# A change to a kernel

A Trainium2 kernel in raw Bass. Each change is traced through the code before it is run; then its result is given, and at the end why.

## The inputs

From the reference program:

~~~python
D_MODEL = 1024
BATCH = 1
SEQ = 256
DEPTH = 2
N_A = DEPTH // 2
N_B = DEPTH - N_A
CONV_W = 3
D_FF = 2816
N_HEADS = 16
N_KV_GROUPS = 4
HPG = N_HEADS // N_KV_GROUPS
HEAD_DIM = 64
CMP_LEN = 32
CMP_STRIDE = 16
CMP_HIDDEN = 128
SLC_LEN = 64
N_SEL = 16
WINDOW = 512
Q_BLOCK = 128
BAND = WINDOW + Q_BLOCK
N_BUCKETS = 32
MAX_DISTANCE = 128
N_KV_SLOTS = 6
EPS = 1e-6
NEG = -1e30
kernel_name = 'yoco_shortconv_nsa_hybrid'
_drawn_inputs = setup_inputs
def setup_inputs(seed: int = 0) -> dict:
    key = jax.random.key(seed)
    k = jax.random.split(key, 20)
    def nrm(kk, shape, scale):
        return jax.random.normal(kk, shape, jnp.float32) * scale
    def gain(kk, shape):
        return 1.0 + 0.02 * jax.random.normal(kk, shape, jnp.float32)
    d, f, hd = D_MODEL, D_FF, N_HEADS * HEAD_DIM
    return {
        'x': nrm(k[0], (BATCH, SEQ, d), 1.0),
        'mix_norm': gain(k[1], (DEPTH, d)),
        'a_w_in': nrm(k[2], (N_A, d, 3 * d), d ** -0.5),
        'a_conv': nrm(k[3], (N_A, CONV_W, d), CONV_W ** -0.5),
        'a_w_out': nrm(k[4], (N_A, d, d), d ** -0.5),
        'ffn_norm': gain(k[5], (DEPTH, d)),
        'ffn_up': nrm(k[6], (DEPTH, d, 2 * f), d ** -0.5),
        'ffn_conv': nrm(k[7], (DEPTH, CONV_W, 2 * f), CONV_W ** -0.5),
        'ffn_down': nrm(k[8], (DEPTH, f, d), f ** -0.5),
        'kv_norm': gain(k[9], (d,)),
        'w_kv': nrm(k[10], (d, N_KV_SLOTS * N_KV_GROUPS * HEAD_DIM), d ** -0.5),
        'cmp_pe': nrm(k[11], (2, CMP_LEN, HEAD_DIM), 0.1),
        'cmp_w1': nrm(k[12], (2, CMP_LEN * HEAD_DIM, CMP_HIDDEN), (CMP_LEN * HEAD_DIM) ** -0.5),
        'cmp_b1': nrm(k[13], (2, CMP_HIDDEN), 0.02),
        'cmp_w2': nrm(k[14], (2, CMP_HIDDEN, HEAD_DIM), CMP_HIDDEN ** -0.5),
        'b_w_qg': nrm(k[15], (N_B, d, hd + 3 * N_HEADS), d ** -0.5),
        'b_w_o': nrm(k[16], (N_B, hd, d), hd ** -0.5),
        'rel_bias': nrm(k[17], (N_BUCKETS, N_HEADS), 0.5),
        'final_norm': gain(k[18], (d,)),
    }
def setup_inputs(seed=0):
    import zlib
    import numpy as np
    out = dict(_drawn_inputs(seed))
    spreads = {}
    factors = {'ffn_norm': 3.358, 'kv_norm': 8.0, 'cmp_pe': 11.04, 'cmp_b1': 47.85, 'final_norm': 8.418}
    for name, (base, spread) in spreads.items():
        noise = np.random.default_rng([zlib.crc32(name.encode()), seed]).standard_normal(out[name].shape)
        drawn = base * np.exp(spread * noise) if base else spread * noise
        out[name] = jnp.asarray(drawn.astype(out[name].dtype))
    for name, factor in factors.items():
        out[name] = (out[name] * factor).astype(out[name].dtype)
    return out
~~~

## The kernel

This version passes the check below. Parts that the changes do not touch are left out, as marked.

~~~python
import math
from contextlib import ExitStack
import numpy as np
import concourse.bass as bass
from concourse import mybir
ALU = mybir.AluOpType
ACT = mybir.ActivationFunctionType
F32 = mybir.dt.float32
F32R = mybir.dt.float32r
P = 128
D = 1024
T = 256
KT = D // P
F = 2816
FU = F // P
AU = D // P
HEADS = 16
GROUPS = 4
HPG = HEADS // GROUPS
HD = 64
CL, CS = 32, 16
NC = (T - CL) // CS + 1
BUCKETS = 32
MAXD = 128
EPS = 1e-6
NEG = -1e30
PW = 1024
PAR = {}
_at = 0
for _name, _n in (("gains", 6 * KT), ("a_taps", 3 * AU), ("f_taps", 2 * 2 * FU * 3), ("pe", 2 * 16),
                  ("b1", 2), ("w2", 2 * HD)):
    PAR[_name] = _at
    _at += _n
NPAR = _at
GAIN = {"mix0": 0, "ffn0": 1, "kv": 2, "mix1": 3, "ffn1": 4, "final": 5}
B_ORDER = ([("cmp", t) for t in range(4)] + [("key", t) for t in range(4)] + [("val", t) for t in range(4)]
           + [("w1", 0), ("gate", 0), ("w1", 1), ("q", 0), ("w1", 2), ("q", 1), ("w1", 3)] + [("q", t) for t in range(2, 8)]
           + [("o", t) for t in range(8)])
NB = len(B_ORDER)
UP_SLOTS, DOWN_SLOTS = 6, 3
AHEAD = 6
WARM = 18
O_FIRST = B_ORDER.index(("o", 0))
Q_BEFORE = 5
Q_ROUND = {1: 5, 4: 6, 7: 7}
O_ROUND = {HEADS: (0, 1), HEADS + 1: (2, 3)}
def q_index(t):
    return B_ORDER.index(("q", t))
NC0 = (P - CL) // CS + 1
def plan_pieces():
    order = [("a", "up", u, c) for u in range(AU) for c in range(3)]
    order += [("f0", "up", u, c) for u in range(FU) for c in range(2)]
    order += [("b", "up", b, 0) for b in range(NB)]
    order += [("f1", "up", u, c) for u in range(FU) for c in range(2)]
    downs = [("a", "down", u, 0) for u in range(AU)] + [("f0", "down", u, 0) for u in range(FU)]
    downs += [("f1", "down", u, 0) for u in range(FU)]
    table = {}
    for keys in (order, downs):
        used, turns = {}, {}
        for n, key in enumerate(keys):
            st, kind, u, c = key
            if kind == "up":
                slot = {"a": 3 * (u % 2) + c, "b": (u + 2) % 6}.get(st, 2 * (u % 3) + c)
            else:
                slot = UP_SLOTS + (u % 3 if st != "a" else {AU - 2: 2, AU - 1: 0}.get(u, u % 2))
            turns[slot] = turns.get(slot, 0) + 1
            table[key] = dict(n=n, slot=slot, turn=turns[slot], prev=used.get(slot))
            used[slot] = n
    return table
def bucket_of(dist):
    half = BUCKETS // 2
    if dist < half:
        return dist
    large = half + int(np.float32(np.log(np.float32(dist) / np.float32(half))) / np.float32(math.log(MAXD / half))
                       * np.float32(BUCKETS - half))
    return min(large, BUCKETS - 1)
def one_hot_of_distances():
    hot = np.zeros((BUCKETS + 1, 512), np.float32)
    for m in range(511):
        hot[bucket_of(255 - m) if m <= 255 else BUCKETS, m] = 1.0
    return hot
def build(nc, xT, par, hot, rel, a_up, a_down, f_up, f_down, b_up, b_down, scratch, out):
    piece = plan_pieces()
    ctx = ExitStack()
    with ctx:
        def sb(name, shape, dt=F32):
            return ctx.enter_context(nc.sbuf_tensor(name, shape, dt))
        def sem(name):
            return ctx.enter_context(nc.semaphore(name))
        x = sb("x", [P, KT, T])
        gx = sb("gx", [P, 2, KT * T], F32R)
        gx_hi, gx_lo = (gx[:, n, :].rearrange("p (k t) -> p k t", k=KT) for n in range(2))
        gq_hi = sb("gq_hi", [P, KT, T], F32R)
        gq_lo = sb("gq_lo", [P, KT, T], F32R)
        w_hi = sb("w_hi", [P, UP_SLOTS + DOWN_SLOTS, PW], F32R)
        w_lo = sb("w_lo", [P, UP_SLOTS + DOWN_SLOTS, PW], F32R)
        staged = sb("staged", [P, UP_SLOTS + 1, PW])
        bias = sb("bias", [P, HEADS, T])
        y = sb("y", [P, 2, 16 * 4 * NC], F32R)
        y_hi, y_lo = y[:, 0, :], y[:, 1, :]
        params = sb("params", [P, NPAR])
        rstd = sb("rstd", [P, T])
        sumsq = sb("sumsq", [P, 2, T])
        ones = sb("ones", [P, P])
        ident = sb("ident", [P, P])
        eps = sb("eps", [P, 1])
        vc = sb("vc", [NC, GROUPS * HD])
        WORK = 8576
        work = sb("work", [P, WORK])
        def part(at, n, rows=P):
            return work[0:rows, at:at + n]
        shifted = part(0, 3 * 2 * 258).rearrange("p (r c t) -> p r c t", r=3, c=2)
        conv = part(1548, 3 * 2 * T).rearrange("p (r c t) -> p r c t", r=3, c=2)
        squares = part(3084, 1024).rearrange("p (b n) -> p b n", b=2)
        deviation = part(4108, T)
        squares_end = [part(3084 + 512 * b, 512) for b in range(4)]
        hot_sb = part(4400, 512, BUCKETS + 1)
        table_sb = part(5424, HEADS, BUCKETS + 1)
        rows_sb = part(5440, 384, HEADS)
        rstd2 = part(5840, T)
        tokens = part(0, 2048).rearrange("p (j g t) -> p j g t", j=2, g=GROUPS)
        block_in = part(2048, 16 * 4 * NC)
        gelu = part(3008, 5 * 120).rearrange("p (k n) -> p k n", k=5)
        gateT = part(3616, T, 3 * HEADS)
        NS = 800
        soft = part(0, 3 * NS).rearrange("p (r n) -> p r n", r=3)
        probsT = part(3 * NS, 2 * 1024).rearrange("p (r n) -> p r n", r=2)
        Q0 = 3 * NS + 2048
        qT = part(Q0, 8 * T).rearrange("p (i t) -> p i t", i=8)
        keysT = part(Q0 + 2048, 2 * (NC + 2 * T)).rearrange("p (a n) -> p a n", a=2)
        vals = part(Q0 + 2048 + 2 * (NC + 2 * T), 2 * 512).rearrange("p (k n) -> p k n", k=2)
        assert Q0 + 3072 + 2 * (NC + 2 * T) <= WORK
        stats = sb("stats", [P, 3, 18])
        gate = sb("gate", [P, 2, 3 * HEADS])
        rowmask = sb("rowmask", [P, 1])
        rstd_t = sb("rstd_t", [P, 4])
        tiny = sb("tiny", [P, 12])
        bank = [ctx.enter_context(nc.psum_tensor(f"bank{i}", [P, 512], F32)) for i in range(8)]
        landed = [sem(f"landed{s}") for s in range(UP_SLOTS + 1)]
        x_landed = [sem(f"x_landed{b}") for b in range(4)]
        par_landed, hot_landed, bias_landed = sem("par_landed"), sem("hot_landed"), sem("bias_landed")
        hi_up, lo_up, used_up = sem("hi_up"), sem("lo_up"), sem("used_up")
        hi_down, lo_down, used_down = sem("hi_down"), sem("lo_down"), sem("used_down")
        scaled, tapped, convolved, silued, y_done, y_hi_done, y_lo_done = (
            {s: sem(f"{n}_{s}") for s in ("a", "f0", "f1")}
            for n in ("scaled", "tapped", "convolved", "silued", "y_done", "y_hi_done", "y_lo_done"))
        acc_done, x_new = sem("acc_done"), sem("x_new")
        gx_hi_done, gx_lo_done = sem("gx_hi_done"), sem("gx_lo_done")
        gq_hi_done, gq_lo_done = sem("gq_hi_done"), sem("gq_lo_done")
        squared, summed, norm_summed = sem("squared"), sem("summed"), sem("norm_summed")
        deviated, rstd_done, padded = sem("deviated"), sem("rstd_done"), sem("padded")
        consts_done, table_done, rows_done, rows_copied = sem("consts_done"), sem("table_done"), sem("rows_done"), sem("rows_copied")
        rows_stored = sem("rows_stored")
        b_evacuated, tokens_shifted, block_done = sem("b_evacuated"), sem("tokens_shifted"), sem("block_done")
        block_hi_done, block_lo_done = sem("block_hi_done"), sem("block_lo_done")
        vals_done, gate_read, gate_exp, gate_turned, gate_step, gate_done = (
            sem("vals_done"), sem("gate_read"), sem("gate_exp"), sem("gate_turned"), sem("gate_step"), sem("gate_done"))
        pre_gelu, gelu_step, gelu_tanh, hidden_done = sem("pre_gelu"), sem("gelu_step"), sem("gelu_tanh"), sem("hidden_done")
        cmp_mm, cmp_done = sem("cmp_mm"), sem("cmp_done")
        scored, biased, exped = sem("scored"), sem("biased"), sem("exped")
        recipd, weighted, normed, normed_far = sem("recipd"), sem("weighted"), sem("normed"), sem("normed_far")
        turned0, turned1, probs0, probs1 = sem("turned0"), sem("turned1"), sem("probs0"), sem("probs1")
        headed, o_hi_done, o_lo_done = sem("headed"), sem("o_hi_done"), sem("o_lo_done")
        zeroed = sem("zeroed")
        x_gained, x_far_gained = sem("x_gained"), sem("x_far_gained")
        out_done, out_far_done, stored = sem("out_done"), sem("out_far_done"), sem("stored")
        NORM = {"a": 0, "f0": 1, "b": 2, "f1": 3, "end": 4}
        GAIN_OF = {"a": "mix0", "f0": "ffn0", "b": "kv", "f1": "ffn1"}
        LAST_PIECE = {"f0": (used_down, piece[("a", "down", AU - 1, 0)]["n"]), "b": (used_down, piece[("f0", "down", FU - 1, 0)]["n"]),
                      "f1": (used_up, piece[("b", "up", NB - 1, 0)]["n"]), "end": (used_down, piece[("f1", "down", FU - 1, 0)]["n"])}
        RSTD_AT = {"a": 2, "f0": 3, "b": 5, "f1": 6, "end": 7}
        def looped(i):
            return not isinstance(i, int)
        ROUNDS = 6
        def gain(name, kt):
            at = PAR["gains"] + GAIN[name] * KT + kt
            return params[:, at:at + 1]
        def tap(st, c, i, k, ring, which):
            if st == "a":
                at = PAR["a_taps"] + 3 * k + which + 3 * ring * i
            else:
                at = PAR["f_taps"] + 3 * ((int(st[1]) * 2 + c) * FU + k) + which + 3 * ring * i
            return params[:, bass.ds(at, 1)]
        def gains_end(eng, queue, tiles, done):
            for kt in tiles:
                queue.wait_ge(squared, 4 * NORM["end"] + kt // 2 + 1)
                eng.tensor_scalar(x[:, kt, :], x[:, kt, :], gain("final", kt), None, ALU.mult).then_inc(done, 1)
        def piece_of(st, kind, k, c):
            return piece[(st, kind, k, c)]
        def before(q, st, kind):
            if st[0] == "f" and kind == "down":
                return max(-1 if q["prev"] is None else q["prev"], q["n"] - DOWN_SLOTS)
            return q["prev"]
        def stride(st, kind):
            return {"a": {"up": 6, "down": 2}}.get(st, {"up": 6, "down": 3})[kind]
        blocks = [y[:], gx[:, :, 0:16 * 4 * NC]]
        hidden = [bank[6], bank[3]]
        def pair_bank(b):
            return bank[b // 2 % 3][:, b % 2 * T:(b % 2 + 1) * T]
        ACC = {"a": 4, "f0": 4, "b": 0, "f1": 0}
        UP = {"a": 0, "f0": 0, "f1": 4}
        NORM_BANK = {"a": 3, "f0": 3, "b": 3, "f1": 7, "end": 7}
        ACC_BEFORE = {"f0": ACC["a"], "b": ACC["f0"], "f1": ACC["b"], "end": ACC["f1"]}
        def q_bank(t):
            return bank[{0: 1, 1: 0, 2: 2}.get(t, 7)][:, 0:T]
        block = ctx.enter_context(nc.Block())
        @block.sync
        def _(sp):
            def load(st, kind, k, c, i=0):
                q = piece_of(st, kind, k, c)
                move = stride(st, kind) * i
                ring = 2 if st == "a" else 3
                s = min(q["slot"], UP_SLOTS)
                if kind == "up":
                    if q["prev"] is not None:
                        sp.wait_ge(lo_up, q["prev"] + 1 + move)
                elif q["n"] > 0 or looped(i):
                    sp.wait_ge(lo_down, q["n"] + move)
                unit = k + ring * i
                if st == "a":
                    src = a_up[unit, c] if kind == "up" else a_down[unit]
                elif st == "b":
                    src = b_up[k] if k < O_FIRST else b_down[k - O_FIRST]
                else:
                    src = f_up[int(st[1]), unit, c] if kind == "up" else f_down[int(st[1]), unit]
                n = 8 * 3 * HEADS if st == "b" and B_ORDER[k][0] == "gate" else PW
                sp.dma_start(staged[:, s, 0:n], src[:, 0:n]).then_inc(landed[s], 16)
            def ups(st, k, i=0):
                for c in range(3 if st == "a" else 2):
                    load(st, "up", k, c, i)
            def b_pieces(first, last):
                for b in range(first, last):
                    load("b", "up", b, 0)
            def x_tiles(b):
                sp.dma_start(x[:, 2 * b:2 * b + 2, :], xT[:, 2 * b:2 * b + 2, :]).then_inc(x_landed[b], 16)
            x_tiles(0)
            sp.dma_start(params[:], par).then_inc(par_landed, 16)
            x_tiles(1)
            load("a", "up", 0, 0)
            x_tiles(2)
            x_tiles(3)
            load("a", "up", 0, 1)
            load("a", "up", 0, 2)
            sp.dma_start(hot_sb, hot).then_inc(hot_landed, 16)
            sp.dma_start(table_sb[0:BUCKETS, :], rel).then_inc(hot_landed, 16)
            ups("a", 1)
# ... lines 247 to 291 left out
            def norm(st):
                k = NORM[st]
                for b in range(1, 3):
                    pool.wait_ge(squared, 4 * k + b + 1)
                    if b > 1:
                        pool.wait_ge(summed, 2 * k + 1)
                    total = sumsq[:].rearrange("p h t -> p (h t)")
                    nc.gpsimd.tensor_tensor(total, total, squares[:, b % 2, :], ALU.add).then_inc(summed, 1)
            def pads(n):
                nc.gpsimd.memset(shifted[:, :, :, 0:2], 0.0).then_inc(padded, 1)
            def rest(st, kind, k, c):
                q = piece_of(st, kind, k, c)
                hi, lo = (hi_up, lo_up) if kind == "up" else (hi_down, lo_down)
                pool.wait_ge(hi, q["n"] + 1)
                pool.wait_ge(lo, q["n"])
                nc.gpsimd.tensor_tensor(w_lo[:, q["slot"], :], staged[:, min(q["slot"], UP_SLOTS), :],
                                        w_hi[:, q["slot"], :].bitcast(F32), ALU.subtract).then_inc(lo, 1)
# ... lines 309 to 353 left out
        def _(act):
            preloads = []
            def preload(func):
                n = len(preloads)
                preloads.append(func)
                nc.scalar.activation(tiny[:, n:n + 1], eps[:], func)
# ... lines 360 to 375 left out
            def norm(st, between=(), meanwhile=()):
                k = NORM[st]
                def leads(b):
                    for kt in (2 * b, 2 * b + 1):
                        nc.scalar.activation(gx_hi[:, kt, :], x[:, kt, :], ACT.Copy,
                                             scale=gain(GAIN_OF[st], kt)).then_inc(gx_hi_done, 1)
                if st == "a":
                    act.wait_ge(par_landed, 16)
                    for b in range(4):
                        act.wait_ge(x_landed[b], 16)
                        leads(b)
                        if b == 1:
                            lead("a", "up", 0, 0)
                    for q in between:
                        lead(*q)
                if st == "end":
                    preload(ACT.Sqrt)
                for b in range(4):
                    if st != "a":
                        act.wait_ge(x_new, 4 * (k - 1) + b + 1)
                    if st not in ("a", "end"):
                        leads(b)
                    if st == "end":
                        dst = squares_end[b]
                    elif b == 0:
                        dst = sumsq[:].rearrange("p h t -> p (h t)")
                    else:
                        if b == 3:
                            act.wait_ge(summed, 2 * k + 1)
                        dst = squares[:, b % 2, :]
                    nc.scalar.activation(dst, x[:, 2 * b:2 * b + 2, :].rearrange("p k t -> p (k t)"),
                                         ACT.Square).then_inc(squared, 1)
                if st != "end":
                    preload(ACT.Sqrt)
                for q in meanwhile:
                    lead(*q)
                act.wait_ge(norm_summed, k + 1)
                q = nc.scalar.activation(deviation, bank[NORM_BANK[st]][:, 0:T], ACT.Sqrt, bias=eps[:], scale=1.0 / D)
                if st == "b":
                    q = nc.scalar.activation(rstd_t[:, 2:4], bank[NORM_BANK[st]][:, T:T + 2], ACT.Sqrt, bias=eps[:], scale=1.0 / D)
                q.then_inc(deviated, 1)
                if st[0] == "f":
                    preload(ACT.Silu)
# ... lines 419 to 443 left out
            def stage(st, nxt):
                if st == "a":
                    step(st, 0, AHEAD_A(0))
                    step(st, 1, AHEAD_A(1))
                    with act.Fori(0, 2) as i:
                        for k in (2, 3):
                            step(st, k, AHEAD_A(k, i), i)
                    step(st, AU - 2, ([("a", "down", AU - 2, 0)] + nxt[0:1], nxt[1:2], nxt[2:3] + [("a", "down", AU - 1, 0)]))
                    step(st, AU - 1, ([], [], nxt[3:]))
                else:
                    step(st, 0, ([], [], [(st, "down", 1, 0)]))
                    with act.Fori(0, ROUNDS) as i:
                        for k in (1, 2, 3):
                            step(st, k, AHEAD_F(st, k, i), i)
                    early, middle, late = AHEAD_F(st, FU - 3)
                    step(st, FU - 3, (early, middle, late + nxt[0:1]))
                    step(st, FU - 2, (nxt[1:2], nxt[2:3], [(st, "down", FU - 1, 0)]))
                    step(st, FU - 1, ([], [], nxt[3:]))
# ... lines 462 to 468 left out
            UB = piece[("b", "up", 0, 0)]["n"]
# ... lines 470 to 494 left out
            for e in range(HEADS + 4):
# ... lines 496 to 508 left out
                if 2 <= e < HEADS + 2:
# ... lines 510 to 513 left out
                    nc.scalar.activation(probsT[:, h % 2, 0:512], bank[4][:], ACT.Copy).then_inc(probs0, 1)
                if e in Q_ROUND:
                    lead("b", "up", q_index(Q_ROUND[e]) + AHEAD, 0)
            for q in WHILE_O:
                lead(*q)
# ... lines 519 to 522 left out
        def _(dve):
            def rest(st, kind, k, c, i=0):
                q = piece_of(st, kind, k, c)
                move = stride(st, kind) * i
                s = min(q["slot"], UP_SLOTS)
                hi, lo = (hi_up, lo_up) if kind == "up" else (hi_down, lo_down)
                dve.wait_ge(hi, q["n"] + 1 + move)
                if (st, kind, k, c) in AFTER_POOL and not looped(i):
                    dve.wait_ge(lo, q["n"])
                n = 8 * 3 * HEADS if st == "b" and B_ORDER[k][0] == "gate" else PW
                nc.vector.tensor_tensor(w_lo[:, q["slot"], 0:n], staged[:, s, 0:n], w_hi[:, q["slot"], 0:n].bitcast(F32),
                                        ALU.subtract).then_inc(lo, 1)
            def norm(st, between=(), meanwhile=()):
                k = NORM[st]
                def residual(b):
                    if b < 3:
                        dve.wait_ge(acc_done, 3 * (k - 1) + b + 1)
                    else:
                        done, n = LAST_PIECE[st]
                        dve.wait_ge(done, n + 1)
                    xb = x[:, 2 * b:2 * b + 2, :].rearrange("p k t -> p (k t)")
                    nc.vector.tensor_tensor(xb, xb, bank[ACC_BEFORE[st] + b][:], ALU.add).then_inc(x_new, 1)
                if st != "a":
                    residual(0)
                    residual(1)
                for b in range(4):
                    if st != "end":
                        for kt in (2 * b, 2 * b + 1):
                            dve.wait_ge(gx_hi_done, 8 * k + kt + 1)
                            if st == "a":
                                dve.wait_ge(par_landed, 16)
                                dve.wait_ge(x_landed[b], 16)
                            nc.vector.scalar_tensor_tensor(gx_lo[:, kt, :], x[:, kt, :], gain(GAIN_OF[st], kt),
                                                           gx_hi[:, kt, :].bitcast(F32), ALU.mult, ALU.subtract).then_inc(gx_lo_done, 1)
                    if st == "a" and b == 1:
                        rest("a", "up", 0, 0)
                    if st != "a" and b < 2:
                        residual(b + 2)
                if st == "end":
                    gains_end(nc.vector, dve, range(KT - 2), x_gained)
                for q in (*between, *meanwhile):
                    rest(*q)
                dve.wait_ge(deviated, k + 1)
                nc.vector.reciprocal(rstd[:], deviation).then_inc(rstd_done, 1)
                if st == "a":
                    dve.wait_ge(rstd_done, 1)
                    nc.vector.tensor_tensor(rstd2, rstd[:], rstd[:], ALU.mult).then_inc(rstd_done, 1)
                elif st == "b":
                    nc.vector.reciprocal(rstd_t[:, 0:2], rstd_t[:, 2:4]).then_inc(rstd_done, 1)
                dve.wait_ge(rstd_done, RSTD_AT[st])
# ... lines 573 to 615 left out
            def stage(st, nxt):
                if st == "a":
                    step(st, 0, AHEAD_A(0))
                    step(st, 1, AHEAD_A(1))
                    with dve.Fori(0, 2) as i:
                        for k in (2, 3):
                            step(st, k, AHEAD_A(k, i), i)
                    step(st, AU - 2, ([("a", "down", AU - 2, 0)] + nxt[0:1], nxt[1:2], nxt[2:3]))
                    step(st, AU - 1, NOTHING)
                else:
                    step(st, 0, ([], [], [(st, "down", 1, 0)]))
                    with dve.Fori(0, ROUNDS) as i:
                        for k in (1, 2, 3):
                            step(st, k, AHEAD_F(st, k, i), i)
                    early, middle, late = AHEAD_F(st, FU - 3)
                    step(st, FU - 3, (early, middle, late + nxt[0:1]))
                    step(st, FU - 2, (nxt[1:2], nxt[2:3], []))
                    step(st, FU - 1, NOTHING)
# ... lines 634 to 642 left out
            UB = piece[("b", "up", 0, 0)]["n"]
            def query(t):
                dve.wait_ge(used_up, UB + q_index(t) + 1)
                nc.vector.scalar_tensor_tensor(backwards(qT[:, t, :]), q_bank(t).rearrange("p (k t) -> p k t", k=2), HD ** -0.5,
                                               rstd[:].rearrange("p (k t) -> p k t", k=2), ALU.mult, ALU.mult).then_inc(b_evacuated, 1)
# ... lines 648 to 713 left out
            for e in range(HEADS + 4):
                if e < HEADS:
# ... lines 716 to 730 left out
                    q.then_inc(biased, 1)
                if e - 1 in Q_ROUND:
                    query(Q_ROUND[e - 1])
                    rest("b", "up", q_index(Q_ROUND[e - 1]) + AHEAD, 0)
                if e >= 5 and e % 2 == 1:
                    i = (e - 5) // 2
# ... lines 737 to 773 left out
        def _(pe):
            def three(out_ap, whi, wlo, xhi, xlo, start, stop):
                nc.tensor.matmul(out_ap, whi, xhi, start=start, stop=False, skip_group_check=True)
                nc.tensor.matmul(out_ap, whi, xlo, start=False, stop=False, skip_group_check=True)
                return nc.tensor.matmul(out_ap, wlo, xhi, start=False, stop=stop, skip_group_check=True)
            def product(q, dst, xh, xl, first, move=0, fresh=None, hi_sem=None):
                s = q["slot"]
                pe.wait_ge(lo_up, q["n"] + 1 + move)
                for kt in range(KT):
                    if fresh is not None:
                        pe.wait_ge(fresh, hi_sem + kt + 1)
                    mm = three(dst, w_hi[:, s, kt * P:kt * P + P], w_lo[:, s, kt * P:kt * P + P],
                               xh[:, kt, :], xl[:, kt, :], first and kt == 0, kt == KT - 1)
                mm.then_inc(used_up, 1)
            def up_place(st, k, c):
                if st == "a":
                    b, half = 2 * (k % 2) + c // 2, c % 2
                else:
                    b, half = UP[st] + k % 3, c
                return bank[b][:, half * T:(half + 1) * T], half == 0
            def up(st, k, i=0):
                fresh = (gx_lo_done, 8 * NORM[st]) if k == 0 else (None, None)
                ring = 2 if st == "a" else 3
                if k >= ring:
                    pe.wait_ge(scaled[st], k - ring + 1 + ring * i)
                move = stride(st, "up") * i
                for c in range(3 if st == "a" else 2):
                    dst, first = up_place(st, k, c)
                    product(piece_of(st, "up", k, c), dst, gx_hi, gx_lo, first, move, *fresh)
# ... lines 803 to 815 left out
            def share(acc, first, last, s, yh, yl):
                for m in range(KT):
                    mm = three(bank[acc + m // 2][:, (m % 2) * T:(m % 2 + 1) * T], w_hi[:, s, m * P:m * P + P],
                               w_lo[:, s, m * P:m * P + P], yh, yl, first and m % 2 == 0, last)
                    if last and m in (1, 3, 5):
                        mm.then_inc(acc_done, 1)
                return mm
            def down(st, k, i=0):
                ring = 2 if st == "a" else 3
                r = k % ring
                q = piece_of(st, "down", k, 0)
                pe.wait_ge(y_lo_done[st], k + 1 + ring * i)
                pe.wait_ge(lo_down, q["n"] + 1 + stride(st, "down") * i)
                first = not looped(i) and k == 0
                last = not looped(i) and k == (AU if st == "a" else FU) - 1
                share(ACC[st], first, last, q["slot"], y_hi[:, r * T:(r + 1) * T], y_lo[:, r * T:(r + 1) * T]).then_inc(used_down, 1)
            def norm(st):
                k = NORM[st]
                if st == "end":
                    for b in range(4):
                        pe.wait_ge(squared, 4 * k + b + 1)
                        for h in range(2):
                            mm = nc.tensor.matmul(bank[NORM_BANK[st]][:, 0:T], ones[:], squares_end[b][:, h * T:h * T + T],
                                                  start=(b, h) == (0, 0), stop=(b, h) == (3, 1), skip_group_check=True)
                    mm.then_inc(norm_summed, 1)
                    return
                pe.wait_ge(summed, 2 * k + 2)
                pe.wait_ge(squared, 4 * k + 4)
                if k == 0:
                    pe.wait_ge(consts_done, 6)
                parts = [sumsq[:, 0, :], sumsq[:, 1, :], squares[:, 1, 0:T], squares[:, 1, T:2 * T]]
                for h, sq in enumerate(parts):
                    mm = nc.tensor.matmul(bank[NORM_BANK[st]][:, 0:T], ones[:], sq, start=h == 0, stop=h == 3, skip_group_check=True)
                if st == "b":
                    for t in range(2):
                        for h, sq in enumerate(parts):
                            mm = nc.tensor.matmul(bank[NORM_BANK[st]][:, T + t:T + t + 1], sq[:, t * P:t * P + P], ones[:, 0:1],
                                                  start=False, stop=h == 3, skip_group_check=True)
                mm.then_inc(norm_summed, 1)
            def stage(st):
                if st == "a":
                    up(st, 0)
                    norm(st)
                    pe.wait_ge(hot_landed, 32)
                    pe.wait_ge(table_done, 1)
                    nc.tensor.matmul(bank[4][0:HEADS, 0:384], table_sb, hot_sb[:, 0:384], start=True, stop=True).then_inc(rows_done, 1)
                    pe.wait_ge(deviated, 1)
                    up(st, 1)
                    for k in (2, 3):
                        up(st, k)
                        down(st, k - 2)
                    with pe.Fori(1, AU // 2 - 1) as i:
                        for k in (2, 3):
                            up(st, k, i)
                            down(st, k - 2, i)
                    down(st, AU - 2)
                    down(st, AU - 1)
                else:
                    together(st, [(piece_of(st, "up", k, c), *up_place(st, k, c)) for k in range(2) for c in range(2)])
                    up(st, 2)
                    down(st, 0)
                    with pe.Fori(0, ROUNDS) as i:
                        for k in (3, 4, 5):
                            up(st, k, i)
                            down(st, k - 2, i)
                    up(st, FU - 1)
                    for k in range(FU - 3, FU):
                        down(st, k)
            pe.wait_ge(consts_done, 1)
            for n in range(WARM):
                nc.tensor.matmul(bank[5][:, 0:P], ones[:], ones[:], start=True, stop=True)
            stage("a")
            stage("f0")
            UB = piece[("b", "up", 0, 0)]["n"]
            def queries(t):
                if t == 3:
                    pe.wait_ge(gate_done, 1)
                elif t > 3:
                    pe.wait_ge(b_evacuated, 8 + t)
                product(piece_of("b", "up", q_index(t), 0), q_bank(t), gq_hi, gq_lo, True)
            def compressed():
                pe.wait_ge(hidden_done, 1)
                hid = gelu[:, 4, :]
                w2 = params[:, PAR["w2"]:PAR["w2"] + 2 * HD]
                nc.tensor.matmul(bank[6][0:HD, 128:188], w2[:, 0:HD], hid[:, 0:60], start=True, stop=True)
                for g in range(GROUPS):
                    mm = nc.tensor.matmul(bank[6][0:NC, 256 + HD * g:256 + HD * g + HD], hid[:, 60 + NC * g:60 + NC * g + NC],
                                          w2[:, HD:2 * HD], start=True, stop=True)
                mm.then_inc(cmp_mm, 1)
            together("b", [(piece_of("b", "up", b, 0), pair_bank(b), b % 2 == 0) for b in range(4)])
            for b in range(4, q_index(Q_BEFORE - 1) + 1):
                what, t = B_ORDER[b]
                q = piece_of("b", "up", b, 0)
                s = q["slot"]
                if what == "key":
                    if b == 6:
                        pe.wait_ge(b_evacuated, 2)
                    product(q, pair_bank(b), gx_hi, gx_lo, b % 2 == 0)
                    continue
                if what == "q":
                    if t == 0:
                        pe.wait_ge(gq_lo_done, 8)
                        pe.wait_ge(b_evacuated, 8)
                    queries(t)
                    if t == 0:
                        pe.wait_ge(gate_exp, 1)
                        for k in range(2):
                            mm = nc.tensor.transpose(bank[7][:, T + 3 * HEADS * k:T + 3 * HEADS * (k + 1)],
                                                     gateT[:, k * P:k * P + P], ident[0:3 * HEADS, 0:3 * HEADS])
                        mm.then_inc(gate_turned, 1)
                    if t == Q_BEFORE - 2:
                        compressed()
                    continue
                pe.wait_ge(lo_up, q["n"] + 1)
                if what == "val":
                    if t == 0:
                        pe.wait_ge(x_new, 8)
                    for tt in range(2):
                        for kk in range(2):
                            kt = 2 * t + kk
                            mm = three(bank[4 + tt][:], gx_hi[:, kt, tt * P:tt * P + P], gx_lo[:, kt, tt * P:tt * P + P],
                                       w_hi[:, s, kk * 512:kk * 512 + 512], w_lo[:, s, kk * 512:kk * 512 + 512],
                                       kt == 0, kt == KT - 1)
                elif what == "w1":
                    j = t // 2
                    if t % 2 == 0:
                        pe.wait_ge(block_lo_done, j + 1)
                    for i8 in range(8):
                        i = 8 * (t % 2) + i8
                        nc.tensor.matmul(hidden[j][:, 0:120].rearrange("p (a n) -> p a n", a=2), w_hi[:, s, i8 * P:i8 * P + P],
                                         blocks[j][:, :, 60 * i:60 * i + 60], start=i == 0, stop=i == 15, skip_group_check=True)
                        mm = nc.tensor.matmul(hidden[j][:, 0:60], w_lo[:, s, i8 * P:i8 * P + P],
                                              blocks[j][:, 0, 60 * i:60 * i + 60], start=False, stop=i == 15, skip_group_check=True)
                elif what == "gate":
                    pe.wait_ge(gq_lo_done, 8)
                    for kt in range(KT):
                        mm = three(bank[7][0:3 * HEADS, 0:T], w_hi[:, s, 48 * kt:48 * kt + 48], w_lo[:, s, 48 * kt:48 * kt + 48],
                                   gq_hi[:, kt, :], gq_lo[:, kt, :], kt == 0, kt == KT - 1)
                mm.then_inc(used_up, 1)
            def scores(e):
                i, p = e // 2, e % 2
                a = i // HPG
                rows = slice(HD * p, HD * p + HD)
                s0, s1 = bank[2 * p], bank[2 * p + 1]
                pe.wait_ge(b_evacuated, 8 + max(i + 1, 2 + p))
                if e >= 2:
                    pe.wait_ge(biased, e - 1)
                near, far = (qT[rows, i, t * P:t * P + P] for t in range(2))
                beside = NC + P
                nc.tensor.matmul(s0[:, 0:beside], near, keysT[rows, a, 0:beside], start=True, stop=True)
                nc.tensor.matmul(s0[:, beside:beside + T], far, keysT[rows, a, NC + T:NC + 2 * T], start=True, stop=True)
                nc.tensor.matmul(s1[:, 0:P], near, keysT[rows, a, NC + T:NC + T + P], start=True, stop=True)
                nc.tensor.matmul(s1[:, P:P + NC + T], far, keysT[rows, a, 0:NC + T], start=True, stop=True).then_inc(scored, 1)
            def project(i):
                if i == 0:
                    pe.wait_ge(biased, HEADS)
                pe.wait_ge(o_lo_done, i + 1)
                q = piece_of("b", "up", O_FIRST + i, 0)
                pe.wait_ge(lo_up, q["n"] + 1)
                share(ACC["b"], i == 0, i == 7, q["slot"], gx_hi[:, i, :], gx_lo[:, i, :]).then_inc(used_up, 1)
            pe.wait_ge(cmp_done, 1)
            pe.wait_ge(vals_done, 2)
            scores(0)
            for e in range(HEADS + 3):
                if e + 1 < HEADS:
                    scores(e + 1)
                if 2 <= e < HEADS + 2:
                    g = e - 2
                    pe.wait_ge(normed, g + 1)
                    pe.wait_ge(normed_far, g + 1)
                    if g >= 1:
                        pe.wait_ge(probs0, g)
                    slc0, slc1, win0, win1 = (SPANS[n][0] for n in (2, 3, 4, 5))
                    for n, at in enumerate((slc0, slc1, win0, win1)):
                        mm = nc.tensor.transpose(bank[4][:, n * P:n * P + P], soft[:, g % 3, at:at + P], ident[:])
                    mm.then_inc(turned0, 1)
                    if g >= 1:
                        pe.wait_ge(probs1, g)
                    for n, at in enumerate((slc1, win1)):
                        nc.tensor.transpose(bank[5][:, n * P:n * P + P], soft[:, g % 3, at + P:at + T], ident[:])
                    if g == 0:
                        pe.wait_ge(zeroed, 1)
                    for n in range(2):
                        at = SPANS[n][0]
                        mm = nc.tensor.transpose(bank[5][0:NC, T + n * P:T + n * P + P], soft[:, g % 3, at:at + NC], ident[:])
                    mm.then_inc(turned1, 1)
                if e >= 3:
                    g = e - 3
                    i, p = g // 2, g % 2
                    grp = head_of(g) // HPG
                    pt = probsT[:, g % 2, :]
                    pe.wait_ge(probs0, g + 1)
                    pe.wait_ge(probs1, g + 1)
                    if p == 0 and i >= 1:
                        pe.wait_ge(o_lo_done, i)
                    dst = bank[6][HD * p:HD * p + HD, 0:T]
                    slc, win = (vals[:, :, n * T + HD * grp:n * T + HD * grp + HD] for n in range(2))
                    nc.tensor.matmul(dst, slc[:, 0], pt[:, 0:T], start=True, stop=False, skip_group_check=True)
                    nc.tensor.matmul(dst, win[:, 0], pt[:, T:2 * T], start=False, stop=False, skip_group_check=True)
                    nc.tensor.matmul(dst[:, P:T], slc[:, 1], pt[:, 512:640], start=False, stop=False, skip_group_check=True)
                    nc.tensor.matmul(dst[:, P:T], win[:, 1], pt[:, 640:768], start=False, stop=False, skip_group_check=True)
                    nc.tensor.matmul(dst, vc[:, HD * grp:HD * grp + HD], pt[0:NC, 768:1024], start=False, stop=True,
                                     skip_group_check=True).then_inc(headed, 1)
                if e in Q_ROUND:
                    queries(Q_ROUND[e])
                for i in O_ROUND.get(e, ()):
                    project(i)
            for i in range(4, 8):
                project(i)
            stage("f1")
            norm("end")
SPANS = [(0, NC0), (16, NC), (32, P), (32 + P, T), (32 + P + T, P), (32 + 2 * P + T, T)]
NARROW, WIDE = (0, 1, 2, 4), (3, 5)
def head_of(e):
    i, p = e // 2, e % 2
    return (2 * (i // HPG) + p) * HPG + i % HPG
def backwards(ap):
    return ap.rearrange("p (k t) -> p k t", k=2)[:, :, ::-1]
NOTHING = ([], [], [])
AFTER_POOL = {("f0", "down", 0, 0), ("f0", "up", 2, 0), ("b", "up", 4, 0), ("f1", "down", 0, 0), ("f1", "up", 2, 0)}
def UPS(st, k, i=0):
    return [(st, "up", k, c, i) for c in range(3 if st == "a" else 2)]
def B_PIECES(a, b):
    return [("b", "up", k, 0) for k in range(a, b)]
def AHEAD_A(k, i=0):
    up = UPS("a", k + 2, i)
    return up[:1], up[1:], [("a", "down", k, 0, i)]
def AHEAD_F(st, k, i=0):
    up = UPS(st, k + 2, i)
    return up[:1], up[1:], [(st, "down", k + 1, 0, i)]
def SOON(st):
    return [(st, "down", 0, 0)] + UPS(st, 2)
WHILE_O = B_PIECES(NB - 2, NB) + UPS("f1", 0) + UPS("f1", 1)
def kernel(x, mix_norm, a_w_in, a_conv, a_w_out, ffn_norm, ffn_up, ffn_conv, ffn_down, kv_norm, w_kv, cmp_pe,
           cmp_w1, cmp_b1, cmp_w2, b_w_qg, b_w_o, rel_bias, final_norm):
    import concourse.bacc as bacc
    from concourse.bass_utils import run_bass_kernel_spmd as run
    c = lambda a: np.ascontiguousarray(np.asarray(a))
    tiles = lambda w, n: c(np.asarray(w).reshape(KT, P, n, P).transpose(2, 1, 0, 3)).reshape(n, P, PW)
    feat = lambda v: np.asarray(v).reshape(-1, P).T
    hd = HEADS * HD
    gains = np.concatenate([feat(v) for v in (mix_norm[0], ffn_norm[0], kv_norm, mix_norm[1], ffn_norm[1], final_norm)], 1)
    a_taps = np.asarray(a_conv)[0].reshape(3, AU, P).transpose(2, 1, 0).reshape(P, -1)
    f_taps = np.asarray(ffn_conv).reshape(2, 3, 2 * FU, P).transpose(3, 0, 2, 1).reshape(P, -1)
    pe = np.asarray(cmp_pe).reshape(2, 16, P).transpose(2, 0, 1).reshape(P, -1)
    w2 = np.asarray(cmp_w2).transpose(1, 0, 2).reshape(P, -1)
    par = np.concatenate([gains, a_taps, f_taps, pe, np.asarray(cmp_b1).T, w2], 1)
    a_up = tiles(np.asarray(a_w_in)[0], 3 * AU).reshape(3, AU, P, PW).transpose(1, 0, 2, 3)
    f_up = np.stack([tiles(w, 2 * FU).reshape(2, FU, P, PW).transpose(1, 0, 2, 3) for w in np.asarray(ffn_up)])
    kv = np.asarray(w_kv).reshape(D, 6, GROUPS * HD)
    kv_tiles = lambda s: list(tiles(kv[:, s], 2))
    val = np.concatenate([kv[:, 3], kv[:, 5]], 1).reshape(4, 2, P, 512).transpose(0, 2, 1, 3).reshape(4, P, PW)
    w1 = np.asarray(cmp_w1).reshape(2, 2, 8, P, P).transpose(0, 1, 3, 2, 4).reshape(4, P, PW)
    qg = np.asarray(b_w_qg)[0]
    heads = [head_of(e) for e in range(HEADS)]
    q = tiles(qg[:, :hd].reshape(D, HEADS, HD)[:, heads].reshape(D, hd), 8)
    g = np.zeros((P, PW), qg.dtype)
    g[:, :8 * 3 * HEADS] = qg[:, hd:].reshape(KT, P, 3 * HEADS).transpose(1, 0, 2).reshape(P, -1)
    sets = {"cmp": kv_tiles(0) + kv_tiles(1), "key": kv_tiles(2) + kv_tiles(4), "val": list(val), "w1": list(w1),
            "gate": [g], "q": list(q)}
    b_up = np.stack([sets[what][t] for what, t in B_ORDER[:O_FIRST]])
    b_down = np.asarray(b_w_o)[0].reshape(HEADS, HD, D)[heads].reshape(8, P, PW)
    arrays = {
        "xT": np.asarray(x)[0].T.reshape(KT, P, T).transpose(1, 0, 2), "par": par, "hot": one_hot_of_distances(),
        "rel": rel_bias, "a_up": a_up, "a_down": np.asarray(a_w_out)[0].reshape(AU, P, PW), "f_up": f_up,
        "f_down": np.asarray(ffn_down).reshape(2, FU, P, PW), "b_up": b_up, "b_down": b_down,
    }
    arrays = {k: c(v) for k, v in arrays.items()}
    nc = bacc.Bacc("TRN2", target_bir_lowering=False, num_devices=1)
    args = [nc.dram_tensor(f"in_{k}", v.shape, F32, kind="ExternalInput").ap() for k, v in arrays.items()]
    scratch = nc.dram_tensor("bias_rows", [HEADS, 384], F32, kind="Internal").ap()
    out = nc.dram_tensor("out", (P, KT, T), F32, kind="ExternalOutput").ap()
    build(nc, *args, scratch, out)
    r = run(nc, [{f"in_{k}": v for k, v in arrays.items()}], core_ids=[0])
    return c(r.results[0]["out"].transpose(2, 1, 0)).reshape(1, T, D)
~~~

## The check

Each version is built for the chip and then run in the instruction-level simulator with its race detector on. The run must end, and the outputs must be finite and agree with the reference within bounds. A version can fail by a data race, a semaphore race, a deadlock, NaN or inf, wrong values, a read of memory that it has not written, or a refusal by the build. The simulator fills memory that was never written with NaN and refuses most reads of bytes that still belong to an earlier tile.

## Change 1, to the kernel above

~~~diff
--- before.py
+++ after.py
@@ -42,8 +42,8 @@
 WARM = 18
 O_FIRST = B_ORDER.index(("o", 0))
 Q_BEFORE = 5
-Q_ROUND = {1: 5, 4: 6, 7: 7}
-O_ROUND = {HEADS: (0, 1), HEADS + 1: (2, 3)}
+Q_ROUND = {1: 5, 2: 6, 6: 7}
+O_ROUND = {HEADS - 1: (0,), HEADS: (1,), HEADS + 1: (2, 3)}
 def q_index(t):
     return B_ORDER.index(("q", t))
 NC0 = (P - CL) // CS + 1
@@ -1020,7 +1020,7 @@
                     queries(Q_ROUND[e])
                 for i in O_ROUND.get(e, ()):
                     project(i)
-            for i in range(4, 8):
+            for i in range(sum(map(len, O_ROUND.values())), 8):
                 project(i)
             stage("f1")
             norm("end")
~~~

### Trace

1. The diff, in order.
   - `Q_ROUND`: query tiles 6 and 7 move from rounds 4 and 7 to rounds 2 and 6. This touches bank 7, `qT`, `used_up`, `b_evacuated`, and the lead and rest of pieces o4 and o5.
   - `O_ROUND`: project(0) moves from round 16 to round 15, and project(1) stays at 16. This touches banks 0 to 3, `biased`, `o_lo_done`, `lo_up`.
   - The tail range starts at `sum(map(len, O_ROUND.values()))`.

2. Tail range. The lengths are 1+1+2 = 4, so it is still range(4, 8). Projections run 0, 1, 2, 3, then 4..7, each once. `first` at i = 0 and `last` at i = 7 hold.

3. Piece numbers within b: q0 = 15, q1 = 17, q2..q7 = 19..24, o0..o7 = 25..32. `AHEAD` = 6, so q5, q6, q7 bring o3 (28), o4 (29), o5 (30). The order of the three entries is unchanged, so counting semaphores `used_up`, `hi_up`, `lo_up` advance in the same piece order. Slots: q6 is (23+2)%6 = 1, o4 is (29+2)%6 = 1, and o4's `prev` is q6.

4. Bank 7 reuse: can queries(6) at PE round 2 overwrite q5 before it is read? It does `pe.wait_ge(b_evacuated, 8 + t)`, that is 14. The queries give 9 for q0 up to 14 for q5, so 14 means q5's read is complete. queries(7) needs 15, q6's evacuation. The bank is ordered.

5. Deadlock in rounds 1 to 3?
   - PE round 1 issues scores(2), then queries(5).
   - DVE round 2 adds bias for 2, then runs query(5), which waits for `used_up` of piece 22, supplied by PE round 1. Its `rest` of 28 needs the ACT lead of round 1.
   - PE round 2 issues scores(3) (`biased` ≥ 2), transposes g = 0 (`normed` ≥ 1, `zeroed`), then queries(6), waiting for DVE round 2's query(5).
   - DVE round 3 adds bias for 3, whose scores came first in PE round 2, then query(6) waits for PE round 2's end.

   Must `normed` for g = 0 come after that DVE wait? Its lines are left out. The old entry 4 had PE transpose g = 2 before queries(6), with DVE waiting in round 5; the relative distance is identical, e−2 against e+1. A special case for g = 0 is visible as `zeroed`, whose increment is left out.

6. ACT in round 2 copies bank 4 for h = 0 and then leads 29. The copy needs turned0 from PE round 2, issued ahead of queries(6). The lead's body is partly left out; what frees slot 1 is q6's `used_up`, also in PE round 2. PE needs DVE round 2's query(5), which needs PE round 1 and comes before the `rest` that needs ACT round 1's lead of 28. No cycle appears among the printed waits.

7. Round 6 and 7: DVE runs query(7) at e = 7, where `e >= 5 and e % 2 == 1` also holds with i = 1. Can the two collide? Formerly query(6) stood at e = 5, also odd, so the pairing of blocks is of a kind already present; query(7) itself needs PE round 6 only. scores(14) at PE round 13 needs `b_evacuated` 16, met from DVE round 7.

8. Earlier `qT` writes: tile 6 occupies work columns 5984 to 6239 and tile 7 6240 to 6495. `rstd2` at 5840 to 6095 overlaps, but its printed writer is stage a only; `keysT` begins at 6496. `soft` and `probsT` end at 4448. Moving tile 6 from round 5 to 3 meets no other occupant in the printed layout.

9. project(0) at round 15 writes banks 0 to 3, the score banks. The last scores, 15, are issued at PE round 14. project(0) does `pe.wait_ge(biased, HEADS)`, 16, so DVE's last read of scores has finished. No later scores exist. The remaining PE work of these rounds, projections apart, uses banks 4, 5 and 6. The PSUM page of the Trainium skill makes two engines in one bank at once an error; this wait separates them.

10. Could that wait hang? In steady rounds, scores(e+2) at the start of PE round e+1 waits for `biased` ≥ e+1, which is the bias of round e. Waiting for bias 15 at the end of round 15 is the same dependency one position earlier, with only the query and project code between. DVE's slot soft[0] for head 15 was last used by head 12, transposed in PE round 14.

11. Operands of project(0): `o_lo_done` ≥ 1 was already required at PE round 5 (g = 2, p = 0). project(1) needs 2, required at round 7; projects 2 and 3 need 4, required at round 11. `lo_up` of o0 comes before o3's increment in DVE round 2. Nothing is read unwritten.

12. Weighing: the riskiest new access is project(0)'s write over the score banks, closed by `pe.wait_ge(biased, HEADS)`. The tightest new ordering is queries(6) one round after queries(5), closed by `b_evacuated` 14. The remaining doubt is in left-out round code. The forecast is a pass.

Verdict before the run: it passes the check (chance of passing: 91 in 100).

### Result

The version passed the check.

## Why change 1 passed

A near version deadlocked:

~~~text
DeadlockException: Deadlock detected!
simulate(): machine quiescent with 50 timeline(s) still parked — deadlock:
  core 0 I-1398: parked on SemWait { wait: SyncWait { sync_type: semaphore, id: 142, ant_name: Some("x_new"), wait_mode: sem_ge_imm, wait_value: Some(12), wait_reg: None }, receive_overhead_ns: 8 }
  core 0 I-2709: parked on SemWait { wait: SyncWait { sync_type: semaphore, id: 116, ant_name: Some("used_up"), wait_mode: sem_ge_imm, wait_value: Some(101), wait_reg: None }, receive_overhead_ns: 7 }
[cut]
~~~

From that version to this one:

~~~diff
--- before.py
+++ after.py
@@ -44,5 +44,5 @@
 Q_BEFORE = 5
 Q_ROUND = {1: 5, 2: 6, 6: 7}
-O_ROUND = {HEADS: (0,), HEADS + 1: (1, 2)}
+O_ROUND = {HEADS - 1: (0,), HEADS: (1,), HEADS + 1: (2, 3)}
 def q_index(t):
     return B_ORDER.index(("q", t))
@@ -1021,5 +1021,5 @@
                 for i in O_ROUND.get(e, ()):
                     project(i)
-            for i in range(4, 8):
+            for i in range(sum(map(len, O_ROUND.values())), 8):
                 project(i)
             stage("f1")
~~~

Two places could break. The first is the project list. Change 1's `O_ROUND` holds four projections, and `for i in range(sum(map(len, O_ROUND.values())), 8)` starts at 4, so projections 0 to 7 run once each. The near version lists only 0, 1 and 2 and starts its tail at `range(4, 8)`, so project(3) never runs and `used_up` misses one increment.

The counts are 24 pieces for a, 44 for f0 and 33 for b, that is 101. DVE's `residual(3)` for f1 waits for `LAST_PIECE["f1"]`, `n` + 1 = 101, and parks: I-2709 shows `used_up`, value 101. Its `x_new` increment would be the twelfth; I-1398 is parked on `x_new` 12, matching ACT's `4 * (k - 1) + b + 1` at k = 3, b = 3.

The second is project(0) at round 15, writing score banks 0 to 3. `pe.wait_ge(biased, HEADS)` holds it until the last head's scores have been read, and scores(15) is already issued at round 14. The earlier query tile 6 is ordered by `b_evacuated` 14.

The deciding rule comes from the code: each piece must be consumed once, because the waits count pieces. The message confirms it.

The trace in hindsight. The forecast was right. Step 2 decided it: the tail starts at 4 and every projection runs once; steps 4, 9 and 10 close bank 7, the score banks and the wait. One slip is in step 11, "projects 2 and 3 need 4": project(2) waits for `o_lo_done` 3, reached by round 9; only project(3) needs 4. The conclusion there stands. Steps 5, 6, 7 and 10 lean on left-out round code of DVE and ACT; the pass settles that no deadlock or race arises there in the simulator. A run on a chip: not run.

To carry over. When a change moves work items between a per-round table and a tail loop, list every index issued and compare the total of increments with the later wait that counts them.
